# A change to a kernel

A Trainium2 kernel in raw Bass. Each change is traced through the code before it is run; then its result is given, and at the end why.

## The inputs

From the reference program:

~~~python
D_MODEL = 1024
BATCH = 1
SEQ = 1024
DEPTH = 1
HEAD_A = 64
N_HEADS_A = 8
C_A = N_HEADS_A * HEAD_A
R_DECAY = 64
R_ICLR = 64
R_VRES = 32
GN_EPS = HEAD_A * 1e-5
C_B = 512
CONV_W = 3
C_C = 512
POOL_WINDOWS = (2, 4, 8, 16)
N_POOL_GROUPS = 4
G_C = C_C // N_POOL_GROUPS
N_BRANCH = 3
BRANCH_W = 512
NORM_EPS = 1e-6
N_RWKV_IN = 4 * C_A + R_DECAY + R_ICLR
N_CONV_IN = 4 * C_B
N_POOL_IN = 2 * C_C
N_GATE_IN = N_BRANCH * D_MODEL
N_IN = N_RWKV_IN + N_CONV_IN + N_POOL_IN + N_GATE_IN
N_META = 16
CHUNK = 64
META_PAD = (-N_META) % CHUNK
N_FGROUPS = 4
FGROUP_DIM = 128
F_WIDTH = N_FGROUPS * FGROUP_DIM
N_HEADS = 8
HEAD_DK = 128
HEAD_DV = 128
QK_WIDTH = N_HEADS * HEAD_DK
V_WIDTH = N_HEADS * HEAD_DV
QKV_WIDTH = 2 * QK_WIDTH + V_WIDTH
CONV_K = 5
SPLIT_SIZES = (F_WIDTH, QKV_WIDTH, V_WIDTH, 4 * N_HEADS, D_MODEL, D_MODEL)
IN_WIDTH = sum(SPLIT_SIZES)
N_GROUPS = 8
EXPERTS_PER_GROUP = 8
N_EXPERTS = N_GROUPS * EXPERTS_PER_GROUP
TOP_K = 2
D_EXPERT = 256
def setup_inputs(seed=0):
    out = dict(first_inputs(seed))
    for name, value in second_inputs(seed + 1).items():
        if name != "x":
            out[name + "_2"] = value
    return out
def setup_inputs(seed=0):
    import zlib
    import numpy as np
    out = dict(_drawn_inputs(seed))
    spreads = {}
    factors = {'rwkv_w_up': 8.0,
     'rwkv_a0': 3.107,
     'rwkv_gn_b': 4.422,
     'a_log_bwd_2': 2.744,
     'out_norm_g_2': 3.628,
     'b_router_group_2': 17.89,
     'b_router_expert_2': 23.167}
    for name, (base, spread) in spreads.items():
        noise = np.random.default_rng([zlib.crc32(name.encode()), seed]).standard_normal(out[name].shape)
        drawn = base * np.exp(spread * noise) if base else spread * noise
        out[name] = jnp.asarray(drawn.astype(out[name].dtype))
    for name, factor in factors.items():
        out[name] = (out[name] * factor).astype(out[name].dtype)
    return out
~~~

## The kernel

This version passes the check below. Parts that the changes do not touch are left out, as marked.

~~~python
from contextlib import ExitStack, nullcontext
import numpy as np
import concourse.bass as bass
from concourse import mybir
F32 = mybir.dt.float32
I32 = mybir.dt.int32
F32R = mybir.dt.float32r
ALU = mybir.AluOpType
ACT = mybir.ActivationFunctionType
AX = mybir.AxisListType
ds = bass.ds
P = 128
# ... lines 13 to 18 left out
C_BR = 512
CT = C_BR // P
N_RWKV_IN = 4 * C_BR + 128
N_CONV_IN = 4 * C_BR
N_POOL_IN = 2 * C_BR
N_IN = N_RWKV_IN + N_CONV_IN + N_POOL_IN + 3 * D
CONV_AT = N_RWKV_IN
POOL_AT = CONV_AT + N_CONV_IN
GATE_AT = POOL_AT + N_POOL_IN
RC = 64
RCH = SEQ // RC
# ... lines 30 to 35 left out
QKV_AT = F_W
Z_AT = QKV_AT + 3 * HEADS * DK
# ... lines 38 to 40 left out
ROWS = 104
NCH = LEN // ROWS
HD = 2 * HEADS
# ... lines 44 to 49 left out
BT = 64
# ... lines 51 to 65 left out
    def __init__(self, eng, sem, base=0):
        self.eng, self.sem, self.base, self.n = eng, sem, base, 0
# ... lines 68 to 71 left out
class Plan:
    def __init__(self, sem, keys):
        self.sem, self.keys, self.n = sem, keys, len(keys)
        self.value = {k: i + 2 for i, k in enumerate(keys)}
        assert len(self.value) == self.n
        self.done = 0
    def begin(self, eng):
        eng.sem_inc(self.sem, 1)
    def wait_turn(self, eng, turn):
        eng.wait_ge(self.sem, turn * self.n + 1)
    def step(self, instruction, *key):
        assert self.keys[self.done % self.n] == key, (self.keys[self.done % self.n], key)
        self.done += 1
        instruction.then_inc(self.sem, 1)
    def wait(self, eng, turn, *key):
        eng.wait_ge(self.sem, turn * self.n + self.value[key])
    def wait_all(self, eng, turn, *keys):
        self.wait(eng, turn, *max(keys, key=self.value.get))
# ... lines 90 to 103 left out
    def sb(self, name, shape, dt=F32):
        return self.ctx.enter_context(self.nc.sbuf_tensor(f"{self.name}_{name}_sb", shape, dt))
    def ps(self, name, shape, dt=F32):
        return self.ctx.enter_context(self.nc.psum_tensor(f"{self.name}_{name}_ps", shape, dt))
    def sem(self, name):
        self.taken.append(self.nc.alloc_semaphore(name=f"{self.name}_{name}"))
        return self.taken[-1]
# ... lines 111 to 114 left out
        st = Stage(nc, ctx, name)
# ... lines 116 to 152 left out
        bank = st.ps("tile_bank", [P, 2, len(self.pcs), 512])
# ... lines 154 to 166 left out
        at = self.column_of(i, u, width) if column is None else slice(column, column + width)
# ... lines 168 to 200 left out
def norm_project(nc, name, src, n_tok, rows, gain, stream, stretches, ident_d, rms_d):
    n_tiles = n_tok // rows
    h_hi, h_lo = stream.h_hi, stream.h_lo
    with ExitStack() as ctx:
        st = Stage(nc, ctx, name)
        ident = st.sb("ident", [P, P])
        rms_cols = st.sb("rms_cols", [P, 2])
        gain_sb = st.sb("gain", [P, D])
        XS, AHEAD = 4, 3
# ... lines 210 to 215 left out
        bank = st.ps("bank", [P, 8, 512])
# ... lines 217 to 236 left out
        first, first_width, _ = stretches[0]
# ... lines 238 to 319 left out
        st = Stage(nc, ctx, "conv")
# ... lines 321 to 332 left out
        step = st.sem("dve_step")
# ... lines 334 to 336 left out
        src = pT[CONV_AT:CONV_AT + N_CONV_IN, :].rearrange("(q r) t -> r q t", q=4)
# ... lines 338 to 389 left out
        st = Stage(nc, ctx, "pool")
# ... lines 391 to 404 left out
        step = st.sem("dve_step")
# ... lines 406 to 482 left out
        st = Stage(nc, ctx, "prep")
# ... lines 484 to 507 left out
        ar = st.sb("ar", [P, RCH, 2, RC])
# ... lines 509 to 516 left out
        step = st.sem("dve_step")
# ... lines 518 to 533 left out
        src = pT[0:4 * C_BR, :].rearrange("(q r) t -> r q t", q=4)
# ... lines 535 to 670 left out
def rwkv_scan(nc, ar_d, bk_d, v_d, wc_d, masks_d, yT_d):
    NP = CT
    ROUNDS = 5
    SLOTS = 4
    with ExitStack() as ctx:
        st = Stage(nc, ctx, "scan")
        masks = st.sb("masks", [P, 4, RC])
        ar = st.sb("ar", [P, SLOTS, NP, 2, RC])
        bk = st.sb("bk", [P, SLOTS, NP, 2, RC])
        vb = st.sb("v", [P, SLOTS, NP, RC])
        wc = st.sb("wc", [P, NP, RCH])
        S = st.sb("S", [P, 2, NP, RC])
        gb = st.sb("gb", [P, 2, NP, 2, RC])
        gk = st.sb("gk", [P, 2, NP, 2, RC])
        tok = st.sb("tok", [P, 2, NP, 3, RC])
        pp = st.sb("p", [P, 2, NP, RC])
        n_ = st.sb("n", [P, 2, NP, RC])
        nt = st.sb("nt", [P, 2, NP, RC])
        rhs = st.sb("rhs", [P, NP, RC])
        U = st.sb("U", [P, NP, RC])
        yo = st.sb("y", [P, 2, NP, RC])
        bank = st.ps("bank", [P, 8, 512])
        GB_B, GK_B, NT_B, TOK_B, P_B, U_B, Y_B, DS_B = 0, 2, 4, (3, 4, 2), 2, 5, 6, 7
# ... lines 694 to 698 left out
        pe = Plan(st.sem("pe_prepared"), [("gb",), ("gk",), ("nT",), ("tok", 0), ("tok", 1), ("tok", 2), ("N", 1), ("T", 1)]
                  + [k for r in later for k in ([("N", r)] if r < ROUNDS else []) + [("T", r), ("P", r - 1)]] + [("P", ROUNDS)])
# ... lines 701 to 703 left out
        pr = Plan(st.sem("pe_recurred"), [("rhs",), ("U",), ("dS",), ("Y",)])
# ... lines 705 to 858 left out
                def add(r):
                    yield place_of("P", r)
                    pe.wait(v, c, "P", r)
                    dv.step(v.tensor_tensor(pp[:, s, :, :], pp[:, s, :, :], bv(P_B), ALU.add), "P", r)
# ... lines 863 to 879 left out
                dr.step(v.tensor_tensor(S[:, 1 - s, :, :], S[:, 1 - s, :, :], wc[:, :, ds(c, 1)].broadcast_to([P, NP, RC]), ALU.mult), "S")
# ... lines 881 to 920 left out
        st = Stage(nc, ctx, "fin")
# ... lines 922 to 943 left out
        step = st.sem("dve_step")
# ... lines 945 to 1025 left out
        st = Stage(nc, ctx, name)
# ... lines 1027 to 1057 left out
            ident = st.sb("ident", [P, P])
# ... lines 1059 to 1085 left out
        bank = st.ps("bank", [P, 8, 512])
# ... lines 1087 to 1119 left out
        step = st.sem("sum_step")
# ... lines 1121 to 1137 left out
        def units(eng, step, first=True, opened=None, behind_first=None, spare=None):
# ... lines 1139 to 1496 left out
def heads_qkv(nc, p2T, taps_d, ones_d, eps_d, qT_d, kT_d, vT_d, tiles):
    with ExitStack() as ctx:
        st = Stage(nc, ctx, "qkv")
# ... lines 1500 to 1517 left out
        bank = st.ps("bank", [P, 2, 512])
# ... lines 1519 to 1527 left out
        pp = Plan(st.sem("sums_step"), [("sum", *w) for w in sums])
# ... lines 1529 to 1531 left out
        src = p2T[QKV_AT:Z_AT, :].rearrange("(q r) t -> r q t", q=3)
# ... lines 1533 to 1548 left out
        def _(v):
# ... lines 1550 to 1556 left out
            with v.Fori(0, HEADS // PER) as g:
                for u in range(PER):
                    h = PER * g + u
                    for q in range(3):
# ... lines 1561 to 1566 left out
                        for k in range(W):
                            if k:
                                dv.wait(v, h, "conv", q, k - 1)
                                ins = v.scalar_tensor_tensor(y[:, q, k % 2, :], x[:, u, q, k:k + N], taps[:, u, q, k:k + 1],
                                                             y[:, q, (k - 1) % 2, :], ALU.mult, ALU.add)
                            else:
                                ins = v.tensor_scalar(y[:, q, 0, :], x[:, u, q, 0:N], taps[:, u, q, 0:1], None, ALU.mult)
# ... lines 1574 to 1656 left out
def fourier_and_decays(nc, p2T, chan_d, fold_d, yfT, alog_d, dtb_d, dirs_d, chunk_mask_d, ident_d, gc_d, tot_d, etot_d, sc_d):
    with ExitStack() as ctx:
        st = Stage(nc, ctx, "four")
# ... lines 1660 to 1671 left out
        dirs = st.sb("dirs", [HD, 2])
        cmask = st.sb("cmask", [HD, N])
        ident = st.sb("ident", [P, P])
# ... lines 1675 to 1677 left out
        ab = st.sb("ab", [HD, N])
        ea = st.sb("ea", [HD, 1])
        g_ = st.sb("g", [HD, N])
# ... lines 1681 to 1688 left out
        bank = st.ps("bank", [P, 8, 512])
        Z_B, Y_B, D_B = 0, 3, 7
# ... lines 1691 to 1746 left out
        def _(t):
# ... lines 1748 to 1771 left out
            for g in range(G):
# ... lines 1773 to 1775 left out
                if g == 1:
                    t.wait_ge(ld, 16 * 9)
                    for n, (src, q) in enumerate(((gc, (dv, 9)), (b, (ac, 1)))):
                        t.wait_ge(*q)
                        for c in range(NCH):
                            at = n * (NCH * HD) + c * HD
# ... lines 1782 to 1893 left out
def delta_scan(nc, p2T, qT_d, kT_d, vT_d, gc_d, etot_d, sc_d, dmask_d, strict_d, ident_d, eye_d, gout_d, ydT):
    R, N, H = ROWS, LEN, HEADS
    CA = 64
    ROUNDS = 5
    part = (slice(0, CA), slice(CA, P))
    rows = (slice(0, CA), slice(CA, R))
    PLACES = 3 * NCH
    with ExitStack() as ctx:
        st = Stage(nc, ctx, "dlt")
        ident = st.sb("ident", [P, P])
# ... lines 1904 to 1906 left out
        eye = st.sb("eye_blocks", [P, CA])
# ... lines 1908 to 1915 left out
        ktok = st.sb("ktok", [R, 3, NCH, P])
        vtok = st.sb("vtok", [R, 3, NCH, P])
        dd = st.sb("dd", [R, 2, NCH, R])
        nt0 = st.sb("nt0", [P, 2, 2, NCH, P])
# ... lines 1920 to 1925 stand in the diff
        S = st.sb("S", [P, 2, 2, P])
        rh = st.sb("rh", [R, 2, P])
        U = st.sb("U", [R, 2, 2, P])
        Uk = st.sb("Uk", [R, 2, P])
        o = st.sb("o", [R, 2, NCH, P])
        sq = st.sb("sq", [R, NCH, P])
        ssq = st.sb("ssq", [R, NCH])
        ms = st.sb("ms", [R, NCH])
# ... lines 1934 to 1940 stand in the diff
        k_ld = st.sems("k_and_q_loaded", 3)
        v_ld = st.sem("v_loaded")
        z_ld = st.sem("z_loaded")
# ... lines 1944 to 1984 stand in the diff
        vr_keys = []
        for k in range(NCH):
            if k:
                vr_keys += [("rhs", k, d) for d in dirs] + o_steps(k - 1)
            if k < NCH - 1:
                vr_keys += [("S", k, d) for d in dirs]
        vr = Plan(st.sem("dve_recurred"), vr_keys + o_steps(NCH - 1))
        ar = Plan(st.sem("act_recurred"), [(x, k, d) for k in range(NCH) for x in ("Uk", "U", "oq") for d in dirs
                                           if not (x == "Uk" and k == NCH - 1) and (x != "oq" or 0 < k < NCH // 2)])
        pd = Plan(st.sem("pe_finished"), [("y", g) for g in range(NG)])
        vd = Plan(st.sem("dve_finished"), [("ms",)] + [("y", g) for g in range(NG)])
        ad = Plan(st.sem("act_finished"), [("square",), ("silu",)])
        gd = Plan(st.sem("pool_finished"), [("rstd",), ("onorm",)])
        block = ctx.enter_context(nc.Block())
        def slot(w, g):
            return bank[:, A_B, 0:GROUPS[g][1] * w].rearrange("p (c w) -> p c w", w=w)
        def cs(g):
            return slice(GROUPS[g][0], GROUPS[g][0] + GROUPS[g][1])
        def chunks(g):
            return enumerate(range(GROUPS[g][0], GROUPS[g][0] + GROUPS[g][1]))
        def blocks(b, n):
# ... lines 2006 to 2017 stand in the diff
                def upto(place):
                    for p in programs:
                        p.upto(place)
# ... lines 2021 to 2035 left out
        def _(sp):
# ... lines 2037 to 2083 left out
                    load_z(h)
                if h + 3 < H:
                    load_k(h + 3)
            store_y(H - 1)
# ... lines 2088 to 2094 stand in the diff
            def prepare(h):
                s = h % 3
                for x, src in (("v", vT[:, :]), ("k", kT[:, s, :])):
                    for g in range(NG):
                        yield a_place[x, g]
                        if (x, g) == ("v", 0):
                            aa.wait_turn(t, h)
                            t.wait_ge(v_ld, 16 * h + 16)
                        elif (x, g) == ("k", 0):
                            aa.wait(t, h, "v", NG - 1)
                            t.wait_ge(k_ld[s], 32 * (h // 3) + 32)
                        else:
                            aa.wait(t, h, x, g - 1)
# ... lines 2108 to 2110 left out
                for i, (x, g) in enumerate(FILLS):
                    yield a_place[x, g]
                    if i:
                        va.wait(t, h, *FILLS[i - 1], 1)
                    else:
                        aa.wait(t, h, "k", NG - 1)
                        if h >= 3:
                            vd.wait(t, h - 3, "y", NG - 1)
                    src = (kT if x == "kk" else qT)[:, s, :]
# ... lines 2120 to 2208 stand in the diff
                for k in range(NCH):
                    if k:
                        vr.wait(t, h, "S", k - 1, 1)
                        ar.wait(t, h, "U", k - 1, 1)
                        for d in dirs:
# ... lines 2214 to 2220 stand in the diff
                        vr.wait_turn(t, h)
                    beside(3 * k)
                    if k:
                        vr.wait(t, h, "rhs", k, 1)
                    for d in dirs:
                        c = chunk(k, d)
                        pr.step(t.matmul(bank[:R, U_B, (2 + d) * P:(3 + d) * P], pp[:, s, d, c, :], rh[:, d, :] if k else vtok[:, s3, c, :],
                                         start=True, stop=True), "U", k, d)
                    beside(3 * k + 1)
                    if k < NCH - 1:
                        ar.wait(t, h, "Uk", k, 1)
# ... lines 2232 to 2245 left out
            def finish(h):
                for g in range(NG):
                    yield d_place["y", g]
                    if g:
                        vd.wait(t, h, "y", g - 1)
                    else:
                        gd.wait(t, h, "onorm")
                        if h + 3 < H:
                            aa.wait(t, h + 3, "k", NG - 1)
                        else:
                            aa.wait_turn(t, H)
                            vd.wait_turn(t, h)
                    for j, c in chunks(g):
                        last = t.transpose(bank[:, A_B, j * R:(j + 1) * R], o[:, h % 2, c, :], ident[:R, :R])
                    pd.step(last, "y", g)
# ... lines 2261 to 2267 stand in the diff
            v.wait_ge(cst, 80)
            v.wait_ge(filled, 2)
            def prepare(h):
                s = h % 2
                for d in dirs:
                    yield a_place["diff", d]
                    if d == 0:
                        v.wait_ge(gs_ld, 96 * h + 96)
                        pa.wait_turn(v, h)
# ... lines 2277 to 2280 left out
                    va.wait(v, h, "diff", d)
                    va.step(v.tensor_tensor(dd[:, d, :, :], dd[:, d, :, :], dmask[:, d, :].unsqueeze(1).broadcast_to([R, NCH, R]),
                                            ALU.min), "clamp", d)
                for x, g in FILLS:
                    yield a_place[x, g]
                    for d in dirs:
                        to = nt0[:R, s, d, cs(g), 0:R] if x == "kk" else dd[:, d, cs(g), :]
                        ga.wait(v, h, "strict", d)
                        pa.wait(v, h, x, g)
# ... lines 2290 to 2304 stand in the diff
                        pr.wait_turn(v, h - 1)
                    for d in dirs:
# ... lines 2307 to 2313 stand in the diff
                s3, s4, s = h % 3, h % 4, h % 2
                def outputs(k):
                    intra = lambda d: bank[:R, O_B, d * P:(d + 1) * P]
                    inter = lambda d: bank[:R, O_B, (2 + d) * P:(3 + d) * P]
                    if k >= NCH // 2:
                        for d in dirs:
                            c = chunk(k, d)
                            pr.wait(v, h, "O", k, 1)
                            vr.wait(v, h, "o", NCH - 1 - k, 1)
                            vr.step(v.scalar_tensor_tensor(o[:, s, c, :], inter(d), sc[:, s4, d, EG, c:c + 1], o[:, s, c, :], ALU.mult, ALU.add),
                                    "oq", k, d)
                    for d in dirs:
                        c = chunk(k, d)
                        pr.wait(v, h, "O", k, 1)
                        if k >= NCH // 2:
                            vr.wait(v, h, "oq", k, d)
                            ins = v.tensor_tensor(o[:, s, c, :], o[:, s, c, :], intra(d), ALU.add)
                        elif k:
                            ar.wait(v, h, "oq", k, 1)
                            ins = v.tensor_tensor(o[:, s, c, :], o[:, s, c, :], intra(d), ALU.add)
                        else:
# ... lines 2335 to 2337 left out
                            ins = v.tensor_copy(o[:, s, c, :], intra(d))
                        vr.step(ins, "o", k, d)
                for k in range(NCH):
# ... lines 2341 to 2349 left out
                    if k < NCH - 1:
                        for d in dirs:
                            c = chunk(k, d)
                            pr.wait(v, h, "dS", k, 1)
                            if k:
                                ins = v.scalar_tensor_tensor(S[:, k % 2, d, :], S[:, (k - 1) % 2, d, :], et[:, s4, d, c:c + 1],
                                                             bank[:, DS_B, d * P:(d + 1) * P], ALU.mult, ALU.add)
                            else:
                                ins = v.tensor_copy(S[:, 0, d, :], bank[:, DS_B, d * P:(d + 1) * P])
# ... lines 2359 to 2361 left out
            def finish(h):
                yield d_place["ms"]
                ad.wait(v, h, "square")
                gd.wait_turn(v, h)
                vd.step(v.tensor_scalar(ms[:, :], ssq[:, :], 1.0 / DK, EPS, ALU.mult, ALU.add), "ms")
                for g in range(NG):
                    yield d_place["y", g]
                    ad.wait(v, h, "silu")
                    pd.wait(v, h, "y", g)
                    a, w = GROUPS[g][0] * R, GROUPS[g][1] * R
                    vd.step(v.scalar_tensor_tensor(zT[:, a:a + w], bank[:, A_B, 0:w], gout[:, 0:1], zT[:, a:a + w], ALU.mult, ALU.mult), "y", g)
# ... lines 2373 to 2379 stand in the diff
                def by_tokens(x, g):
                    pa.wait(a_, h, x, g)
                    if (x, g) == ("v", 0) and h >= 3:
                        pr.wait_turn(a_, h - 2)
                        vr.wait_turn(a_, h - 2)
                    aa.step(a_.activation((vtok if x == "v" else ktok)[:, s, cs(g), :], slot(P, g)[:R], ACT.Copy), x, g)
                def exp(d):
                    va.wait(a_, h, "clamp", d)
# ... lines 2388 to 2397 left out
                by_tokens("k", 0)
                yield a_place["clamp", 1]
                exp(1)
                yield a_place["k", 1]
# ... lines 2402 to 2408 stand in the diff
                                          bank[:R, A_B, 0:4 * R].rearrange("p (c w) -> p c w", w=R), ACT.Copy), "T", u)
            def invert(h):
# ... lines 2411 to 2431 stand in the diff
                    beside(3 * k)
                    if k < NCH - 1:
                        for d in dirs:
                            c = chunk(k, d)
                            pr.wait(a_, h, "U", k, 1)
                            ar.step(a_.activation(Uk[:, d, :], bank[:R, U_B, (2 + d) * P:(3 + d) * P], ACT.Copy, scale=sc[:, s4, d, KDEC, c:c + 1]), "Uk", k, d)
                    for d in dirs:
                        pr.wait(a_, h, "U", k, 1)
                        ar.step(a_.activation(U[:, k % 2, d, :], bank[:R, U_B, (2 + d) * P:(3 + d) * P], ACT.Copy), "U", k, d)
                    beside(3 * k + 1)
                    if 0 < k < NCH // 2:
                        if k == 1 and h >= 2:
                            pd.wait_turn(a_, h - 1)
# ... lines 2445 to 2461 left out
        def _(g_):
# ... lines 2463 to 2466 left out
            g_.wait_ge(filled, 2)
            def prepare(h):
                s = h % 2
                for d in dirs:
                    yield a_place["clamp", d]
                    aa.wait(g_, h, "exp", d)
                    if h >= 2:
                        pb.wait_turn(g_, h - 1)
                    ga.step(g_.tensor_tensor(nt0[:R, s, d, :, 0:R], dd[:, d, :, :], sc[:, h % 4, d, NBETA, :].unsqueeze(2).broadcast_to([R, NCH, R]),
                                             ALU.mult), "nbeta", d)
                    ga.wait(g_, h, "nbeta", d)
                    ga.step(g_.tensor_tensor(nt0[:R, s, d, :, 0:R], nt0[:R, s, d, :, 0:R], strict[:, :].unsqueeze(1).broadcast_to([R, NCH, R]),
# ... lines 2479 to 2495 stand in the diff
                        p = rows[x]
                        n = p.stop - p.start
                        gb.step(g_.tensor_tensor(pp[p, s, d, :, p], pc[p, d * NCH:(d + 1) * NCH, 0:n],
                                                 sc[p, s4, d, BETA, :].unsqueeze(2).broadcast_to([n, NCH, n]), ALU.mult), "p", d, x)
            def finish(h):
                yield d_place["rstd"]
                vd.wait(g_, h, "ms")
                gd.wait_turn(g_, h)
                gd.step(g_.tensor_tensor(rstd[:, :], ms[:, :], neghalf[:, :], ALU.pow), "rstd")
                gd.wait(g_, h, "rstd")
                gd.step(g_.tensor_tensor(o[:, h % 2, :, :], o[:, h % 2, :, :], rstd[:, :].unsqueeze(2).broadcast_to([R, NCH, P]), ALU.mult), "onorm")
            windows(prepare, invert, lambda h, beside: None, finish)
def expert_blocks(nc, lg, cst_d, hn_d, wg_d, wu_d, wd_d, weight_d, y_d, resid2, gain_d, out):
    with ExitStack() as ctx:
        st = Stage(nc, ctx, "ex")
        R, NT = ROWS, NCH
        half = NT // 2
        NA = 2 * NT
# ... lines 2514 to 2516 left out
        WS = TURN
        XS = PT
        H = D // 2
        assert M == 2 and 2 * BT == P
        ident = st.sb("ident", [P, P])
        iota = st.sb("iota", [P, N_BLK])
        part = st.sb("part", [P, 1])
        steps = st.sb("block_steps", [P, MAX_OV])
        before = st.sb("before", [P, P])
# ... lines 2526 to 2554 left out
        bank = st.ps("bank", [P, 8, 512])
        X_B, GU_B, HT_B, Y_B = 0, 2, 4, 6
# ... lines 2557 to 2619 left out
        at = {"shifted": 6, "picked": 21, "gap": 22}
        def in_use(eng, i, q):
            return eng.If(i * PT + q < pairs[eng])
        def done(i, b, before=0):
            return i * TURN + (b + 1 + before)
        def pair(i, q, before=0):
# ... lines 2626 to 2724 left out
        def _(t):
# ... lines 2726 to 2753 left out
            def gate_up(i, b):
                s, at, ws = (b // 2) % XS, (b % 2) * BT, b % WS
# ... lines 2756 to 2816 left out
        def _(v):
# ... lines 2818 to 2826 left out
            elm, both, e1 = (ew[:, n, :, :] for n in range(3))
# ... lines 2828 to 3101 left out
~~~

## The check

Each version is built for the chip and then run in the instruction-level simulator with its race detector on. The run must end, and the outputs must be finite and agree with the reference within bounds. A version can fail by a data race, a semaphore race, a deadlock, NaN or inf, wrong values, a read of memory that it has not written, or a refusal by the build. The simulator fills memory that was never written with NaN and refuses most reads of bytes that still belong to an earlier tile. The race detector takes semaphore waits and drains, with what follows from them, as order. Queue order serves between TensorE's matmuls and transposes, except in the row-tile case below; on another engine it does not order a compute instruction's write after an earlier compute instruction's read, whatever the distance. It also counts as data races, when nothing orders them, two engines on one PSUM bank and 32-partition quadrant, reads included; two matmuls from different row tiles of one tiling mode into one bank and quadrant; and two Pool instructions in which different Q7 cores both read or both write the same 16 partitions, the cores being counted from each operand's start partition. A wait on an engine's compute instruction covers its earlier compute instructions. Most reads of SBUF or PSUM bytes last written under another tensor's name are refused, padding included.

## Change 1, to the kernel above

~~~diff
--- before.py
+++ after.py
@@ -1920,6 +1920,7 @@
         qkT = st.sb("qkT", [R, 3, 2, NCH, R])
         nn = st.sb("powers", [P, 2, 2 * NCH, 2, CA])
         pc = st.sb("p_blocks", [P, 2 * NCH, CA])
+        nti = st.sb("nt_and_one", [P, NCH, CA])
         pt = st.sb("pt", [P, NCH, CA])
         ym = st.sb("ym", [P, NCH, CA])
         pp = st.sb("p", [R, 2, 2, NCH, R])
@@ -1934,7 +1935,7 @@
         rstd = st.sb("rstd", [R, NCH])
         zT = st.sb("zT", [P, N])
         bank = st.ps("bank", [P, 8, 512])
-        U_B, DS_B, O_B, NT_B, P_B, A_B = 0, 1, 2, 3, 5, 7
+        U_B, DS_B, O_B, NT_B, P_B, A_B = 0, 1, 2, (3, 4), (5, 6), 7
         cst = st.sem("consts_loaded")
         filled = st.sem("constants_filled")
         gs_ld = st.sem("decays_loaded")
@@ -1944,41 +1945,52 @@
         stored = st.sem("y_stored")
         dirs, halves = range(2), range(2)
         chunk = lambda k, d: k if d == 0 else NCH - 1 - k
-        NU = 2 * NCH // 4
-        mats = lambda u: range(4 * u, 4 * u + 4)
-        of_mat = lambda m: (m // NCH, m % NCH)
+        NU = 3
+        unit_at = (0, 4, 7, NCH)
+        unit = lambda u: range(unit_at[u], unit_at[u + 1])
+        us = lambda u, d=0: slice(d * NCH + unit_at[u], d * NCH + unit_at[u + 1])
+        powers = [(r, u) for r in range(1, ROUNDS + 1) for u in range(NU)]
         NF = 3
-        fill_of = lambda u: u // 2
-        fill = lambda f: range(8 * f, min(8 * f + 8, 2 * NCH))
-        powers = [(r, u) for r in range(1, ROUNDS + 1) for u in range(NU)]
+        fill = ([(0, c) for c in range(8)], [(1, c) for c in range(8)], [(d, c) for c in (8, 9) for d in dirs])
+        fill_bank = (NT_B[0], P_B[0], NT_B[0])
+        cross = (range(0, 8), range(8, NCH))
+        assert NCH == 10
+        TU = 2 * NCH // 4
+        t_mats = lambda u: [(m // NCH, m % NCH) for m in range(4 * u, 4 * u + 4)]
         NG = len(GROUPS)
         hc = lambda g: range(g * NCH // 2, (g + 1) * NCH // 2)
         hs = lambda g: slice(g * NCH // 2, (g + 1) * NCH // 2)
         FILLS = [("kk", 0), ("qk", 0), ("kk", 1), ("qk", 1), ("kk", 2), ("qk", 2)]
         a_place = {("v", 0): 2, ("v", 1): 3, ("v", 2): 4, ("k", 0): 5, ("k", 1): 6, ("k", 2): 7,
                    ("diff", 0): 2, ("clamp", 0): 3, ("diff", 1): 4, ("clamp", 1): 5,
-                   **{key: 11 + i for i, key in enumerate(FILLS)}, **{("T", u): 18 + u for u in range(NU)}}
+                   **{key: 11 + i for i, key in enumerate(FILLS)}, **{("T", u): 18 + u for u in range(TU)}}
         d_place = {"square": 1, "ms": 2, "rstd": 2, "silu": 6, ("y", 0): 8, ("y", 1): 9, ("y", 2): 10}
         pe_order = [("n", f) for f in range(NF)]
         for i, w in enumerate(powers):
             pe_order += [("NT", *w)] + ([("P", *powers[i - 1])] if i else [])
         pe_order += [("P", *powers[-1])] + [(x, g) for x in ("pt", "ym", "w") for g in halves]
-        weight = {"n": 5, "NT": 10, "P": 5, "pt": 6, "ym": 6, "w": 6}
+        weight = {"n": 6, "NT": 9, "P": 5, "pt": 6, "ym": 6, "w": 6}
         b_place, so_far = {}, 0
         for key in pe_order:
             b_place[key] = so_far * (PLACES - 1) // sum(weight[x[0]] for x in pe_order)
             so_far += weight[key[0]]
-        pa = Plan(st.sem("pe_prepared"), [(x, g) for x in "vk" for g in range(NG)] + FILLS + [("T", u) for u in range(NU)])
+        pa = Plan(st.sem("pe_prepared"), [(x, g) for x in "vk" for g in range(NG)] + FILLS + [("T", u) for u in range(TU)])
         va = Plan(st.sem("dve_prepared"), [(x, d) for d in dirs for x in ("diff", "clamp")]
                   + [(x, g, d) for x, g in FILLS for d in dirs])
         aa = Plan(st.sem("act_prepared"), [("v", 0), ("v", 1), ("exp", 0), ("v", 2), ("k", 0), ("exp", 1), ("k", 1), ("k", 2)]
-                  + [("T", u) for u in range(NU)])
+                  + [("T", u) for u in range(TU)])
         ga = Plan(st.sem("pool_prepared"), [(x, d) for d in dirs for x in ("nbeta", "strict")])
-        pb = Plan(st.sem("pe_inverted"), pe_order)
-        ab = Plan(st.sem("act_inverted"), [("n", f) for f in range(NF)] + [("NT", *w) for w in powers] + [("pt", g) for g in halves])
-        vb = Plan(st.sem("dve_inverted"), [("P", *w) for w in powers] + [("ym", g) for g in halves]
+        in_order = lambda first, second: [k for i, w in enumerate(powers) for k in [(first, *w)] * (first != "" and w[0] <= last_of[first])
+                                          + ([(second, *powers[i - 1])] if i else [])] + [(second, *powers[-1])]
+        last_of = {"NT": ROUNDS, "cNT": ROUNDS - 1, "nti": ROUNDS}
+        pb = Plan(st.sem("pe_straight"), [x for x in pe_order if x[0] != "ym"])
+        px = Plan(st.sem("pe_crossed"), [("n", z) for z in range(2)] + in_order("NT", "P") + [("ym", g) for g in halves])
+        ab = Plan(st.sem("act_straight"), [("n", f) for f in range(NF)] + [("NT", *w) for w in powers] + [("pt", g) for g in halves])
+        ax = Plan(st.sem("act_crossed"), in_order("cNT", "P"))
+        vb = Plan(st.sem("dve_straight"), [("P", *w) for w in powers] + [("ym", g) for g in halves]
                   + [("w", g, d) for g in halves for d in dirs])
-        gb = Plan(st.sem("pool_inverted"), [("pc", f) for f in range(NF)] + [("p", d, x) for d in dirs for x in halves])
+        vx = Plan(st.sem("dve_crossed"), [("pc", z) for z in range(2)] + [("nti", *w) for w in powers])
+        gb = Plan(st.sem("pool_inverted"), [("pc", f) for f in (0, 2)] + [("p", d, x) for d in dirs for x in halves])
         pr = Plan(st.sem("pe_recurred"), [(x, k, d) for k in range(NCH) for x in ("KS", "U", "dS", "O") for d in dirs
                                           if not (x == "KS" and k == 0) and not (x == "dS" and k == NCH - 1)])
         o_steps = lambda k: [(x, k, d) for x in (("o",) if k < NCH // 2 else ("oq", "o")) for d in dirs]
@@ -2006,12 +2018,6 @@
             return bank[:, b, 0:n * CA].rearrange("p (m w) -> p m w", w=CA)
         def tk(c):
             return slice(c * R, (c + 1) * R)
-        def nt_bank(key):
-            fills = [x for x in pe_order if x[0] in ("n", "NT", "pt", "w")]
-            return NT_B + fills.index(key) % 2
-        def p_bank(key):
-            fills = [x for x in pe_order if x[0] in ("P", "ym")]
-            return P_B + fills.index(key) % 2
         def windows(prepare, invert, recur, finish):
             def beside(*programs):
                 programs = [Beside(p) for p in programs]
@@ -2088,7 +2094,7 @@
             sp.wait_ge(stored, 16 * H)
         @block.tensor
         def _(t):
-            for plan in (pa, pb, pr, pd):
+            for plan in (pa, pb, px, pr, pd):
                 plan.begin(t)
             t.wait_ge(cst, 80)
             t.wait_ge(filled, 2)
@@ -2120,89 +2126,106 @@
                     for j, c in chunks(g):
                         last = t.matmul(bank[:R, A_B, j * R:(j + 1) * R], src[:, tk(c)], kT[:, s, tk(c)], start=True, stop=True)
                     pa.step(last, x, g)
-                for u in range(NU):
+                for u in range(TU):
                     yield a_place["T", u]
                     if u:
                         aa.wait(t, h, "T", u - 1)
                     else:
                         va.wait(t, h, *FILLS[-1], 1)
-                    for j, m in enumerate(mats(u)):
-                        d, c = of_mat(m)
+                    for j, (d, c) in enumerate(t_mats(u)):
                         last = t.transpose(bank[:R, A_B, j * R:(j + 1) * R], dd[:, d, c, :], ident[:R, :R])
                     pa.step(last, "T", u)
             def invert(h):
                 s = h % 2
-                nt = lambda r, m, p: nt0[p, s, m // NCH, m % NCH, p] if r == 0 else nn[p, r % 2, m, 1, :]
-                n = lambda r, m, p: nn[p, r % 2, m, 0, :]
+                nt = lambda r, d, c, p: nt0[p, s, d, c, p] if r == 0 else nn[p, r % 2, d * NCH + c, 1, :]
+                n = lambda r, d, c, p: nn[p, r % 2, d * NCH + c, 0, :]
+                other = lambda p: part[1 - part.index(p)]
+                def straight(b, at, lhsT, rhs):
+                    for p in part:
+                        last = t.matmul(bank[p, b, at * CA:(at + 1) * CA], lhsT(p), rhs(p), start=True, stop=True)
+                    return last
+                def crossed(b, at, lhsT, rhs):
+                    for p in part:
+                        last = t.matmul(bank[other(p), b, at * CA:(at + 1) * CA], lhsT(p), rhs(p), start=True, stop=True)
+                    return last
+                eye_of = lambda p: ident[p, p]
                 for f in range(NF):
                     yield b_place["n", f]
                     if f == 0:
                         va.wait(t, h, *FILLS[-1], 1)
                         ab.wait_turn(t, h)
+                        ax.wait_turn(t, h)
                         vb.wait_turn(t, h)
                     elif f == 2:
                         ab.wait(t, h, "n", 0)
-                    b = nt_bank(("n", f))
-                    for j, m in enumerate(fill(f)):
-                        for p in part:
-                            last = t.matmul(bank[p, b, j * CA:(j + 1) * CA], nt(0, m, p), ident[p, p], start=True, stop=True)
+                    for j in range(len(fill[f])):
+                        d, c = fill[f][j]
+                        last = straight(fill_bank[f], j, lambda p: nt(0, d, c, p), eye_of)
+                        if f < 2 and j < len(cross[f]):
+                            last_x = crossed((NT_B[1], P_B[1])[f], j, lambda p: nt(0, 1, cross[f][j], p), eye_of)
                     pb.step(last, "n", f)
+                    if f < 2:
+                        px.step(last_x, "n", f)
                 def product(i):
                     r, u = powers[i]
                     yield b_place["P", r, u]
                     ab.wait(t, h, "NT", r, u)
+                    vx.wait(t, h, "nti", r, u)
+                    if i:
+                        vb.wait(t, h, "P", *powers[i - 1])
+                        ax.wait(t, h, "P", *powers[i - 1])
                     if r == 1:
-                        gb.wait(t, h, "pc", fill_of(u))
-                    if i >= 2:
-                        vb.wait_all(t, h, *(("P", *powers[j]) for j in (i - 2, i - NU) if j >= 0))
-                    b = p_bank(("P", r, u))
-                    for j, m in enumerate(mats(u)):
-                        for p in part:
-                            last = t.matmul(bank[p, b, j * CA:(j + 1) * CA], nt(r, m, p), pc[p, m, :], start=True, stop=True)
+                        gb.wait(t, h, "pc", 2 if u == NU - 1 else 0)
+                    for j, c in enumerate(unit(u)):
+                        last = straight(P_B[0], j, lambda p: nt(r, 0, c, p), lambda p: pc[p, c, :])
+                        last_x = crossed(P_B[1], j, lambda p: nti[p, c, :], lambda p: pc[p, NCH + c, :])
                     pb.step(last, "P", r, u)
+                    px.step(last_x, "P", r, u)
                 for i, (r, u) in enumerate(powers):
                     yield b_place["NT", r, u]
-                    if i < 2:
-                        ab.wait(t, h, "n", i + 1)
+                    if i == 0:
+                        ab.wait(t, h, "n", 2)
+                        vx.wait(t, h, "pc", 1)
                     else:
-                        ab.wait(t, h, "NT", *powers[i - 2])
-                    b = nt_bank(("NT", r, u))
-                    for j, m in enumerate(mats(u)):
+                        ab.wait(t, h, "NT", *powers[i - 1])
+                        vx.wait(t, h, "nti", *powers[i - 1])
+                        q = min(i - 1, NU * (ROUNDS - 1) - 1)
+                        ax.wait(t, h, "cNT", *powers[q])
+                    for j, c in enumerate(unit(u)):
                         if r < ROUNDS:
-                            for p in part:
-                                t.matmul(bank[p, b, 2 * j * CA:(2 * j + 1) * CA], nt(r - 1, m, p), n(r - 1, m, p), start=True, stop=True)
-                        at = (2 * j + 1 if r < ROUNDS else j) * CA
-                        for p in part:
-                            last = t.matmul(bank[p, b, at:at + CA], n(r - 1, m, p), nt(r - 1, m, p), start=True, stop=True)
+                            straight(NT_B[0], 2 * j, lambda p: nt(r - 1, 0, c, p), lambda p: n(r - 1, 0, c, p))
+                            crossed(NT_B[1], 2 * j, lambda p: nt(r - 1, 1, c, p), lambda p: n(r - 1, 1, c, p))
+                        at = 2 * j + 1 if r < ROUNDS else j
+                        last = straight(NT_B[0], at, lambda p: n(r - 1, 0, c, p), lambda p: nt(r - 1, 0, c, p))
+                        last_x = crossed(NT_B[1], at, lambda p: n(r - 1, 1, c, p), lambda p: nt(r - 1, 1, c, p))
                     pb.step(last, "NT", r, u)
+                    px.step(last_x, "NT", r, u)
                     if i:
                         yield from product(i - 1)
                 yield from product(len(powers) - 1)
                 for g in halves:
                     yield b_place["pt", g]
                     vb.wait(t, h, "P", *powers[-1])
-                    b = nt_bank(("pt", g))
+                    ax.wait(t, h, "P", *powers[-1])
                     for j, c in enumerate(hc(g)):
                         for d in dirs:
                             p = part[d]
-                            last = t.matmul(bank[p, b, j * CA:(j + 1) * CA], pc[p, d * NCH + c, :], ident[p, p], start=True, stop=True)
+                            last = t.matmul(bank[p, NT_B[g], j * CA:(j + 1) * CA], pc[p, d * NCH + c, :], ident[p, p], start=True, stop=True)
                     pb.step(last, "pt", g)
                 for g in halves:
                     yield b_place["ym", g]
-                    b = p_bank(("ym", g))
                     for j, c in enumerate(hc(g)):
                         for d in dirs:
                             to, of = part[d], part[1 - d]
-                            last = t.matmul(bank[to, b, j * CA:(j + 1) * CA], nt0[of, s, d, c, to], pc[of, d * NCH + c, :], start=True, stop=True)
-                    pb.step(last, "ym", g)
+                            last = t.matmul(bank[to, P_B[g], j * CA:(j + 1) * CA], nt0[of, s, d, c, to], pc[of, d * NCH + c, :], start=True, stop=True)
+                    px.step(last, "ym", g)
                 for g in halves:
                     yield b_place["w", g]
                     ab.wait(t, h, "pt", g)
                     vb.wait(t, h, "ym", g)
-                    b = nt_bank(("w", g))
                     for j, c in enumerate(hc(g)):
                         for p in part:
-                            last = t.matmul(bank[p, b, j * CA:(j + 1) * CA], pt[p, c, :], ym[p, c, :], start=True, stop=True)
+                            last = t.matmul(bank[p, NT_B[g], j * CA:(j + 1) * CA], pt[p, c, :], ym[p, c, :], start=True, stop=True)
                     pb.step(last, "w", g)
             def recur(h, beside):
                 s3, s = h % 3, h % 2
@@ -2214,7 +2237,7 @@
                             pr.step(t.matmul(bank[:R, U_B, d * P:(d + 1) * P], kT[:, s3, tk(chunk(k, d))], S[:, (k - 1) % 2, d, :],
                                              start=True, stop=True), "KS", k, d)
                     else:
-                        aa.wait(t, h, "T", NU - 1)
+                        aa.wait(t, h, "T", TU - 1)
                         vb.wait(t, h, "w", 1, 1)
                         gb.wait(t, h, "p", 1, 1)
                         ar.wait_turn(t, h)
@@ -2261,7 +2284,7 @@
             windows(prepare, invert, recur, finish)
         @block.vector
         def _(v):
-            for plan in (va, vb, vr, vd):
+            for plan in (va, vb, vx, vr, vd):
                 plan.begin(v)
             v.memset(neghalf[:, :], -0.5)
             v.memset(pp[:, :, :, :, :].rearrange("r s d c t -> r (s d c t)"), 0.0).then_inc(filled, 1)
@@ -2290,15 +2313,37 @@
                         va.step(v.tensor_tensor(to, to, slot(R, g)[:R], ALU.mult), x, g, d)
             def invert(h):
                 s, s4 = h % 2, h % 4
-                for r, u in powers:
+                wide = lambda k: eye[:, :].unsqueeze(1).broadcast_to([P, k, CA])
+                for z in range(2):
+                    yield b_place["n", z]
+                    px.wait(v, h, "n", z)
+                    if z == 0:
+                        pb.wait_turn(v, h)
+                        gb.wait_turn(v, h)
+                    c = cross[z]
+                    vx.step(v.tensor_tensor(pc[:, NCH + c.start:NCH + c.stop, :], blocks((NT_B[1], P_B[1])[z], len(c)), wide(len(c)), ALU.add), "pc", z)
+                def add(r, u):
                     yield b_place["P", r, u]
                     pb.wait(v, h, "P", r, u)
-                    m = slice(4 * u, 4 * u + 4)
-                    vb.step(v.tensor_tensor(pc[:, m, :], pc[:, m, :], blocks(p_bank(("P", r, u)), 4), ALU.add), "P", r, u)
+                    if r == 1:
+                        gb.wait(v, h, "pc", 2)
+                    vb.step(v.tensor_tensor(pc[:, us(u), :], pc[:, us(u), :], blocks(P_B[0], len(unit(u))), ALU.add), "P", r, u)
+                for i, (r, u) in enumerate(powers):
+                    yield b_place["NT", r, u]
+                    px.wait(v, h, "NT", r, u)
+                    k = len(unit(u))
+                    if r < ROUNDS:
+                        square = bank[:, NT_B[1], 0:2 * k * CA].rearrange("p (m x w) -> p m x w", x=2, w=CA)[:, :, 1, :]
+                    else:
+                        square = blocks(NT_B[1], k)
+                    vx.step(v.tensor_tensor(nti[:, us(u), :], square, wide(k), ALU.add), "nti", r, u)
+                    if i:
+                        yield from add(*powers[i - 1])
+                yield from add(*powers[-1])
                 for g in halves:
                     yield b_place["ym", g]
-                    pb.wait(v, h, "ym", g)
-                    vb.step(v.tensor_copy(ym[:, hs(g), :], blocks(p_bank(("ym", g)), NCH // 2)), "ym", g)
+                    px.wait(v, h, "ym", g)
+                    vb.step(v.tensor_copy(ym[:, hs(g), :], blocks(P_B[g], NCH // 2)), "ym", g)
                 for g in halves:
                     yield b_place["w", g]
                     if h >= 2:
@@ -2307,7 +2352,7 @@
                         to, of = rows[d], rows[1 - d]
                         w = of.stop - of.start
                         pb.wait(v, h, "w", g)
-                        vb.step(v.tensor_tensor(pp[to, s, d, hs(g), of], blocks(nt_bank(("w", g)), NCH // 2)[to, :, 0:w],
+                        vb.step(v.tensor_tensor(pp[to, s, d, hs(g), of], blocks(NT_B[g], NCH // 2)[to, :, 0:w],
                                                 sc[to, s4, d, BETA, hs(g)].unsqueeze(2).broadcast_to([to.stop - to.start, NCH // 2, w]), ALU.mult),
                                 "w", g, d)
             def recur(h, beside):
@@ -2373,7 +2418,7 @@
             windows(prepare, invert, recur, finish)
         @block.scalar
         def _(a_):
-            for plan in (aa, ab, ar, ad):
+            for plan in (aa, ab, ax, ar, ad):
                 plan.begin(a_)
             def prepare(h):
                 s = h % 3
@@ -2402,7 +2447,7 @@
                 by_tokens("k", 1)
                 yield a_place["k", 2]
                 by_tokens("k", 2)
-                for u in range(NU):
+                for u in range(TU):
                     yield a_place["T", u]
                     pa.wait(a_, h, "T", u)
                     aa.step(a_.activation(qkT[:, s, :, :, :].rearrange("r d c t -> r (d c) t")[:, 4 * u:4 * u + 4, :],
@@ -2411,21 +2456,35 @@
                 for f in range(NF):
                     yield b_place["n", f]
                     pb.wait(a_, h, "n", f)
-                    m = fill(f)
-                    ab.step(a_.activation(nn[:, 0, m.start:m.stop, 0, :], blocks(nt_bank(("n", f)), len(m)), ACT.Copy), "n", f)
-                for r, u in powers:
+                    if f < 2:
+                        to = nn[:, 0, f * NCH:f * NCH + 8, 0, :]
+                        src = blocks(fill_bank[f], 8)
+                    else:
+                        to = nn[:, 0, :, 0, :].rearrange("p (d c) w -> p c d w", d=2)[:, 8:NCH, :, :]
+                        src = bank[:, fill_bank[f], 0:4 * CA].rearrange("p (c d w) -> p c d w", d=2, w=CA)
+                    ab.step(a_.activation(to, src, ACT.Copy), "n", f)
+                def take_crossed(r, u):
+                    yield b_place["P", r, u]
+                    px.wait(a_, h, "P", r, u)
+                    ax.step(a_.activation(pc[:, us(u, 1), :], blocks(P_B[1], len(unit(u))), ACT.Copy), "P", r, u)
+                for i, (r, u) in enumerate(powers):
                     yield b_place["NT", r, u]
+                    k = len(unit(u))
                     pb.wait(a_, h, "NT", r, u)
-                    b, m = nt_bank(("NT", r, u)), slice(4 * u, 4 * u + 4)
                     if r < ROUNDS:
-                        ins = a_.activation(nn[:, r % 2, m, :, :].rearrange("p m x w -> p (m x w)"), bank[:, b, :], ACT.Copy)
+                        both = lambda d: nn[:, r % 2, us(u, d), :, :].rearrange("p m x w -> p (m x w)")
+                        ab.step(a_.activation(both(0), bank[:, NT_B[0], 0:2 * k * CA], ACT.Copy), "NT", r, u)
+                        px.wait(a_, h, "NT", r, u)
+                        ax.step(a_.activation(both(1), bank[:, NT_B[1], 0:2 * k * CA], ACT.Copy), "cNT", r, u)
                     else:
-                        ins = a_.activation(nn[:, r % 2, m, 1, :], blocks(b, 4), ACT.Copy)
-                    ab.step(ins, "NT", r, u)
+                        ab.step(a_.activation(nn[:, r % 2, us(u), 1, :], blocks(NT_B[0], k), ACT.Copy), "NT", r, u)
+                    if i:
+                        yield from take_crossed(*powers[i - 1])
+                yield from take_crossed(*powers[-1])
                 for g in halves:
                     yield b_place["pt", g]
                     pb.wait(a_, h, "pt", g)
-                    ab.step(a_.activation(pt[:, hs(g), :], blocks(nt_bank(("pt", g)), NCH // 2), ACT.Copy), "pt", g)
+                    ab.step(a_.activation(pt[:, hs(g), :], blocks(NT_B[g], NCH // 2), ACT.Copy), "pt", g)
             def recur(h, beside):
                 s4, s = h % 4, h % 2
                 for k in range(NCH):
@@ -2479,17 +2538,21 @@
                                              ALU.mult), "strict", d)
             def invert(h):
                 s, s4 = h % 2, h % 4
-                for f in range(NF):
+                for f in (0, 2):
                     yield b_place["n", f]
                     ab.wait(g_, h, "n", f)
                     pb.wait_turn(g_, h)
+                    px.wait_turn(g_, h)
                     gb.wait_turn(g_, h)
-                    m = fill(f)
-                    gb.step(g_.tensor_tensor(pc[:, m.start:m.stop, :], nn[:, 0, m.start:m.stop, 0, :],
-                                             eye[:, :].unsqueeze(1).broadcast_to([P, len(m), CA]), ALU.add), "pc", f)
+                    m = slice(0, 8) if f == 0 else slice(8, NCH)
+                    gb.step(g_.tensor_tensor(pc[:, m, :], nn[:, 0, m, 0, :],
+                                             eye[:, :].unsqueeze(1).broadcast_to([P, m.stop - m.start, CA]), ALU.add), "pc", f)
                 for d in dirs:
-                    yield b_place["P", ROUNDS, NU - 1 if d else NU // 2]
-                    vb.wait(g_, h, "P", ROUNDS, NU - 1 if d else NU // 2)
+                    yield b_place["P", ROUNDS, NU - 1]
+                    if d == 0:
+                        vb.wait(g_, h, "P", ROUNDS, NU - 1)
+                    else:
+                        ax.wait(g_, h, "P", ROUNDS, NU - 1)
                     if h >= 2:
                         pr.wait_turn(g_, h - 1)
                     for x in halves:
~~~

### Trace

1. The hunks in order.
 - Buffers: `nti` [P, NCH, CA] F32 is added. `NT_B` becomes banks (3, 4) and `P_B` becomes (5, 6).
 - Tables: `NU = 3` with units 0-3, 4-6, 7-9 per direction. `fill` is redefined; `fill_bank` = (3, 5, 3) and `cross` are new. `TU = 5` takes over the T transposes.
 - Plans: pb, ab and vb become "straight"; px, ax and vx are new; gb has pc only for fills 0 and 2.
 - `nt_bank` and `p_bank` are removed.
 - PE: `straight` and `crossed` matmuls in n, P and NT; pt, ym and w go to fixed banks.
 - DVE: crossed pc, nti, and d=0 adds. ACT: fill copies, NT copies, `cNT`, and crossed P copies. Pool: pc for d=0 only, and p waits on vb or ax.

2. Do the plan keys match the steps?
 - px keys: n0, n1, NT0, NT1, P0, NT2, P1, ..., NT14, P13, P14, ym0, ym1. PE steps px in that order.
 - ax keys: cNT0, cNT1, P0, ..., with cNT stopping at r=4 (index 11). ACT steps cNT only under `if r < ROUNDS`, and then P(i-1).
 - vx is pc0, pc1, nti0 to nti14. vb is P, ym, w. gb is pc0, pc2, then p by d and x.
 - `last_of` is defined after the lambda but before its first call. The assertion in `step` holds throughout.

3. Does the data land on the right partitions for d=1?
 - Take block A on partitions 0-63 in nt0. The straight fill puts n in nn[0] on 0-63. The crossed fill puts N on 64-127, and DVE adds the eye into pc there.
 - r=1: the squares go crossed, so nn[1] and nti hold A on 64-127. The product reads nti and pc on 64-127 and writes 0-63.
 - r=2: nn and nti are on 0-63, and pc is on 0-63. The output is on 64-127.
 - r=5: nti is on 64-127, as is pc after round 4. The output is on 0-63, where ym and p read it.
 - (N^k + I) times P replaces P plus a product, so a copy by ACT suffices. Values agree.

4. Fill 2 layout. The source order is c8d0, c8d1, c9d0, c9d1, viewed as (c d w). The target `"p (d c) w -> p c d w"` sliced 8:10 matches. `cross` has 8 and 2 chunks, so vx pc covers pc[10:18] and then pc[18:20]. Every element of pc is written before it is read: 0:8 and 8:10 come from Pool.

5. Is nti overwritten while a product reads it? DVE's nti3 rewrites unit 0, which P0 reads. PE order is NT0, NT1, P0, NT2, P1, NT3. DVE does `px.wait(v, h, "NT", r, u)` for NT3, which covers P0. The read of nti0 by P0 has `vx.wait(t, h, "nti", r, u)`. Closed.

6. Is nn[0] overwritten while Pool reads it for pc? ACT's NT(2,0), index 3, waits for PE's NT3. That follows P0, which waited `gb.wait(t, h, "pc", 0)`. NT(2,2), index 5, follows P2, which waited on pc 2. The read is ordered before the write.

7. Row tiles. In the rounds, banks 3 and 5 get straight matmuls and banks 4 and 6 crossed ones. Within a bank, each quadrant has one row tile.
 - pt g=1 writes bank 4 straight, after `vb.wait` and `ax.wait` on the last P. Those steps waited on PE's last products, so the crossed NT writes are complete.
 - ym g=0 writes bank 5 crossed. The straight products were read under vb P14, on which PE had waited.
 - The next head's n waits `vb.wait_turn`, which covers the ym and w reads. The row-tile switches are ordered.

8. Does PE write a bank that is still being read?
 - Bank 3: NT i waits ab NT i-1.
 - Bank 4: NT i waits nti i-1 and cNT i-1. At i=13, 14 q is held at 11, since round 5 has no cNT.
 - Banks 5 and 6: product i waits vb and ax P i-1. For i=0, NT0 had waited ab n 2, which covers fill 1's reader, and vx pc 1.
 PE against each reader is covered.

9. Do two readers share a bank? Bank 3 in the rounds: ACT only. Bank 5: DVE. Bank 6: ACT, after DVE's pc1, which PE waited on. Bank 4 is different.
 - DVE, index 0: `px.wait(v, h, "NT", r, u)`, then `square = bank[:, NT_B[1], 0:2 * k * CA]...`, read by `vx.step(... "nti", r, u)`.
 - ACT, index 0: `px.wait(a_, h, "NT", r, u)`, then `ax.step(a_.activation(both(1), bank[:, NT_B[1], 0:2 * k * CA], ACT.Copy), "cNT", r, u)`.
 Both read bank 4 on all 128 partitions, and k=4 makes ACT read all 2 KiB of the bank.

10. Is there an edge between these two reads? ACT's `invert` waits only on pb and px; it has no wait on vx or vb. DVE's waits in the same stretch are px, pb and gb; none is on ax or ab.
 - For cNT0 to follow nti0, a PE step seen by ACT would have to follow `vx.wait ... nti 0`. The first such PE step is NT1, after px NT0.
 - In the other direction, DVE would need a PE step after `ax.wait ... cNT 0`, again NT1.
 - ACT's preceding straight copy of bank 3 only delays it in time and is not seen by DVE.
 The edges meet only at PE's NT1, so nti0 and cNT0 are unordered.

11. A middle trip and the last. Index 5: both wait for px NT5 and both read bank 4 with k=3; DVE's earlier work is add(3), which ACT does not see. Neither orders the pair. Round 5 (indices 12-14) has only nti on bank 4, so it is clean. The pair occurs at indices 0-11 of every head.
 - The Trainium skill's PSUM page says ACT and DVE on one bank and quadrant collide, a read against a read included, and that neither party stalls. The check counts it too.

12. Deadlock. PE's NT i needs nti i-1 and cNT i-1. DVE places nti i-1 before add(i-2), and ACT places cNT i-1 before take_crossed(i-2). Add(i-1) needs P(i-1), which PE issues after NT i. Pool's pc 2 needs only ab n 2. No cycle is visible.

13. Build. nti adds 10·64·4 = 2560 bytes per partition. The total cannot be formed with allocation lines left out. Each new DVE instruction has one PSUM input, Pool touches SBUF only, and matmul outputs start at partition 0 or 64. No refusal is visible.

14. Weighing. Values, partitions, plan order and PE-side reuse hold. The fault is bank 4: nti on DVE and cNT on ACT are released by the same px value with nothing between them. It arises on every schedule from the first head's NT(1,0), so the race detector is expected to report a PSUM bank conflict.

Verdict before the run: it fails with a data race (chance of passing: 4 in 100).

### Result

The version failed with a data race.

~~~text
PsumBankConflict: PSUM bank conflict (core 0): Activation READ(dlt_bank_ps) and the earlier DVE READ(dlt_bank_ps) both use PSUM bank 4, partitions 0-31, and nothing orders them: the earlier instruction is DVE instruction #1150 and engine Activation is only synchronized with DVE instructions through #1149.
Prior Instruction I-20768 : DVE TensorTensor wait:S[dlt_pe_crossed]>=4 out=[dt.float32@dlt_nt_and_one_sb_set:[[640, 128], [1, 256]]] in=[dt.float32@dlt_bank_ps_set+2112:[[4096, 128], [128, 4], [1, 64]], dt.float32@dlt_eye_blocks_sb_set:[[64, 128], [0, 4], [1, 64]]] op=AluOpType.add  update:S[dlt_dve_crossed]++1
Current Instruction I-23178 : ACT Activation wait:S[dlt_pe_crossed]>=4 out=[dt.float32@dlt_powers_sb_set+3840:[[5120, 128], [1, 512]]] in=[dt.float32@dlt_bank_ps_set+2048:[[4096, 128], [1, 512]], 0, 1, 0] func=ActivationFunctionType.Copy  update:S[dlt_act_crossed]++1
~~~

## Trying a fix

Steps 9 and 10 found it: `dlt_pe_crossed` >= 4 is NT(1, 0), DVE #1150 is `nti` 0, and ACT's bank 4 read is `cNT` 0, synchronized only through #1149. ACT needs a wait on `nti` of the same unit, in rounds 1 to 4.

~~~diff
--- before.py
+++ after.py
@@ -2476,4 +2476,5 @@
                         ab.step(a_.activation(both(0), bank[:, NT_B[0], 0:2 * k * CA], ACT.Copy), "NT", r, u)
                         px.wait(a_, h, "NT", r, u)
+                        vx.wait(a_, h, "nti", r, u)
                         ax.step(a_.activation(both(1), bank[:, NT_B[1], 0:2 * k * CA], ACT.Copy), "cNT", r, u)
                     else:
~~~

Each crossed ACT copy now follows the DVE read of the same bank 4 unit, and PE's next NT already waits for both. Round 5 has no such pair. The new risk is a deadlock: DVE's `nti` i needs PE's NT i and earlier adds, none of which needs `cNT` i, but the interleaving with `recur` rests partly on left-out lines. Another fault hidden behind the first conflict is possible; banks 3, 5 and 6 show none. Chance of passing: 88 in 100.

The patched version passed the check.

The run confirms that the bank 4 conflict is gone, and that no deadlock or second fault shows in the simulator; the patched version was not run on a chip. The added wait cures the fault: it orders the two reads in rounds 1 to 4. It gives up the overlap of `nti` and `cNT` of one unit. The kept `px.wait` before it is now implied by the wait on `nti`.

## Why change 1 failed

The rule that decides the case is on the Trainium skill's PSUM page and in the check: two engines on one bank and quadrant at the same time collide, reads included, and the check fails any such pair that nothing orders.

In the kernel before the change, only ACT read the NT banks during the rounds, and DVE read the P banks.

Overlapping reads would harm trn2: the page measured `PSUM_COLLISION`, status 1004 and mostly wrong reader data. Whether this pair overlaps in time on a chip is not run.

The trace in hindsight. The forecast before the first run was right, by the real cause. Steps 9 and 10 decided it: two readers of bank 4, and no edge before PE's NT1. Two claims go beyond the evidence. Step 11's "The pair occurs at indices 0-11 of every head" follows only the waits inside `invert`; programs interleaved with it carry other waits, some in left-out lines. "Every schedule" in step 14 has the same gap. Step 12's "Pool's pc 2 needs only ab n 2" is too narrow: Pool also waits there for the previous turn of `pb`, `px` and `gb`. Those waits add no cycle within a head. The message confirms the first pair, at turn 0 since the wait value is 4; later indices and heads are not shown. The pass of the patched version, which keeps the crossed layout and every wait of the failing version, supports steps 3, 7 and 12 in simulation only.

To carry over. When a change gives a PSUM bank a second reading engine, look for an order between the two readers wherever they share a 32-partition quadrant. It may be a wait of one on the other, or a chain through a third engine, as from DVE's `pc` 1 through PE to ACT on bank 6. Being released by the same PE step does not order two readers, and a later PE wait on both does not order them against each other.
